# A change to a kernel

A Trainium2 kernel in raw Bass. Each change is traced through the code before it is run; then its result is given, and at the end why.

## The inputs

From the reference program:

~~~python
D_MODEL = 1024
BATCH = 1
SEQ = 512
DEPTH = 2
HEAD_DIM = 64
N_GROUP_HEADS = 4
GROUP_WIDTH = N_GROUP_HEADS * HEAD_DIM
MIX_WIDTH = 4 * GROUP_WIDTH
MLA_Q_RANK = 256
MLA_KV_RANK = 128
MLA_NOPE = 64
MLA_ROPE = 32
MLA_V = 64
SWA_KV_HEADS = 2
SWA_WINDOW = 128
IDX_HEADS = 8
IDX_DIM = 32
DSA_TOPK = 256
FOX_HEADS = 4
D_FF = 4 * D_MODEL
ROPE_THETA = 10000.0
Q_BLOCK = 128
EPS = 1e-6
IN_SPLITS = (
    MLA_Q_RANK, MLA_KV_RANK, MLA_ROPE,
    GROUP_WIDTH, SWA_KV_HEADS * HEAD_DIM, SWA_KV_HEADS * HEAD_DIM,
    GROUP_WIDTH, GROUP_WIDTH, GROUP_WIDTH, IDX_HEADS * IDX_DIM, IDX_DIM, IDX_HEADS,
    GROUP_WIDTH, GROUP_WIDTH, GROUP_WIDTH, FOX_HEADS,
)
IN_WIDTH = sum(IN_SPLITS)
DEPTH_2 = 1
DN_HEADS = 8
DN_DK = 128
DN_DV = 128
DN_QK_WIDTH = DN_HEADS * DN_DK
DN_WIDTH = DN_HEADS * DN_DV
CONV_K = 4
CHUNK = 64
DIL_CONFIGS = ((128, 1), (512, 4), (2048, 16))
HEADS_PER_GROUP = 4
ATTN_HEADS = HEADS_PER_GROUP * len(DIL_CONFIGS)
ATTN_HEAD_DIM = 64
def setup_inputs(seed=0):
    out = dict(first_inputs(seed))
    for name, value in second_inputs(seed + 1).items():
        if name != "x":
            out[name + "_2"] = value
    return out
def setup_inputs(seed=0):
    import zlib
    import numpy as np
    out = dict(_drawn_inputs(seed))
    spreads = {}
    factors = {'mla_q_norm': 8.0,
     'mla_kv_norm': 5.834,
     'swa_sinks': 8.0,
     'fox_b_f': 2.816,
     'norm_w_2': 6.739,
     'ada_b_2': 7.878,
     'a_log_2': 2.984,
     'dn_norm_w_2': 8.0,
     'final_norm_w_2': 2.79}
    for name, (base, spread) in spreads.items():
        noise = np.random.default_rng([zlib.crc32(name.encode()), seed]).standard_normal(out[name].shape)
        drawn = base * np.exp(spread * noise) if base else spread * noise
        out[name] = __import__('jax').numpy.asarray(drawn.astype(out[name].dtype))
    for name, factor in factors.items():
        out[name] = (out[name] * factor).astype(out[name].dtype)
    return out
~~~

## The kernel

This version passes the check below. Parts that the changes do not touch are left out, as marked.

~~~python
import itertools
from contextlib import ExitStack, contextmanager
import numpy as np
import concourse.bass as bass
from concourse import mybir
F32 = mybir.dt.float32
F32R = mybir.dt.float32r
BF16 = mybir.dt.bfloat16
ACT = mybir.ActivationFunctionType
ALU = mybir.AluOpType
AX_X = mybir.AxisListType.X
P = 128
S = 512
D = 1024
T = S // P
KD = D // P
# ... lines 17 to 31 left out
VALUES_W = V_MLA + 256
# ... lines 33 to 40 left out
SPLIT_RING = 3
SLOT = 1056
PAIR_SLOT = 1088
# ... lines 44 to 51 left out
    for _ in range(n):
        pe.matmul(bank[:, 0:P], ident_half[:], ident_half[:], start=True, stop=True)
class WeightRing:
    def __init__(self, nc, ctx):
        self.buf = ctx.enter_context(nc.sbuf_tensor("weight_ring", [P, RING, SLOT], F32))
        self.pairs = ctx.enter_context(nc.sbuf_tensor("weight_pairs", [P, SPLIT_RING, 2, PAIR_SLOT], F32R))
        self.landed = [ctx.enter_context(nc.semaphore(f"weights_landed_{i}")) for i in range(RING)]
        self.rounded = ctx.enter_context(nc.semaphore("weights_rounded"))
        self.split = ctx.enter_context(nc.semaphore("weights_split"))
        self.items_done = ctx.enter_context(nc.semaphore("items_done"))
# ... lines 62 to 72 left out
    def send(self, sp, end):
        self.send_up_to(sp, min(len(self.items), RING + (end - 1 + SPLIT_RING if end else 0)))
# ... lines 75 to 85 left out
    def high(self, act, using):
        while self.n_high < min(len(self.items), using + SPLIT_RING):
            i, n = self.n_high, self.size(self.n_high)
            act.wait_ge(self.landed[i % RING], self.goal[i])
            if i >= SPLIT_RING:
                act.wait_ge(self.items_done, i - SPLIT_RING + 1)
            act.activation(self.pairs[:, i % SPLIT_RING, 0, 0:n], self.buf[:, i % RING, 0:n],
                           ACT.Copy).then_inc(self.rounded, 1)
            self.n_high += 1
    def low(self, dve, using):
        while self.n_low < min(len(self.items), using + SPLIT_RING):
            i, n = self.n_low, self.size(self.n_low)
            dve.wait_ge(self.rounded, i + 1)
            dve.tensor_tensor(self.pairs[:, i % SPLIT_RING, 1, 0:n], self.buf[:, i % RING, 0:n],
                              self.pairs[:, i % SPLIT_RING, 0, 0:n].bitcast(F32), ALU.subtract).then_inc(self.split, 1)
            self.n_low += 1
    def take(self, pe):
        i = self.taken
        self.taken += 1
        pe.wait_ge(self.split, i + 1)
        return [self.pairs[:, i % SPLIT_RING, j, 0:self.size(i)].rearrange("p (k c) -> p k c", k=self.chunks(i))
                for j in (0, 1)]
    def used(self, last_matmul):
        last_matmul.then_inc(self.items_done, 1)
    def sems(self):
        return self.landed + [self.rounded, self.split, self.items_done]
def product(pe, out, lhs, rhs, start, stop):
    pe.matmul(out, lhs[0], rhs[0], start=start, stop=False)
    pe.matmul(out, lhs[0], rhs[1], start=False, stop=False)
    return pe.matmul(out, lhs[1], rhs[0], start=False, stop=stop)
@contextmanager
def stage(nc, names):
    with ExitStack() as ctx:
        sems = [ctx.enter_context(nc.semaphore(n)) for n in names.split()]
        yield sems
        clear(nc, sems)
class Part:
    def __init__(self, nc, ctx):
        self.nc, self.ctx, self.block, self.made = nc, ctx, None, []
    def sems(self, prefix, names):
        made = [self.ctx.enter_context(self.nc.semaphore(f"{prefix}_{n}")) for n in names.split()]
        self.made += made
        return made
# ... lines 129 to 136 left out
def clear(nc, sems):
    nums = sorted(s.num for s in sems)
    starts = [n for n in nums if n - 1 not in nums]
    for start in starts:
        end = start
        while end in nums:
# ... lines 143 to 152 left out
    for side, (high, low) in enumerate(((0, 1), (2, 3))):
# ... lines 154 to 160 left out
def opening(part, nc, sb, psum, weights, x, operand, small, a):
    ident = sb("ident", [P, P])
    ones = sb("ones", [P, P])
    causal = sb("causal", [P, S])
    gate_forms = sb("gate_forms", [P, 8])
    form_rows = nc.inline_tensor(gate_columns(), name="gate_columns")
    ident_half = sb("ident_half", [P, P], BF16)
# ... lines 168 to 178 left out
    with ExitStack() as ctx:
        early = ctx.enter_context(nc.sbuf_tensor("early_root", [P, 1], F32))
        window = ctx.enter_context(nc.sbuf_tensor("window", [P, 2 * P], F32))
# ... lines 182 to 185 left out
        sems, block = part.sems("opening", TAIL_SEMS + " filled cleared masked formed gains_landed vectors_landed others_landed "
                                "vectors_turned stored halved sinks_turned x_landed_0 x_landed_1 x_landed_2 x_landed_3"), part.block
        filled, cleared, masked, formed, gains_landed, vectors_landed, others_landed, vectors_turned, stored, halved = sems[-15:-5]
# ... lines 189 to 288 left out
        def _(pool):
            own = Chain(pool, masked)
            pool.wait_ge(filled, 1)
            own(pool.affine_select(out=ident[:], in_=ident[:], compare_op=ALU.not_equal, fill=1.0, base=0,
                                   pattern=[[-1, P]], channel_multiplier=1))
            pool.wait_ge(filled, 4)
            own(pool.affine_select(out=causal[:], in_=causal[:], compare_op=ALU.is_ge, fill=MASKED, base=S - P,
                                   pattern=[[-1, S]], channel_multiplier=1))
            own(pool.affine_select(out=window[:], in_=window[:], compare_op=ALU.is_ge, fill=MASKED, base=P,
                                   pattern=[[-1, 2 * P]], channel_multiplier=1))
            own(pool.affine_select(out=window[:], in_=window[:], compare_op=ALU.is_gt, fill=MASKED, base=0,
                                   pattern=[[1, 2 * P]], channel_multiplier=-1))
# ... lines 301 to 303 left out
TAIL_SEMS = ("gain_landed tile_done summed gated squared totalled rooted renormed squared_again rooted_again scaled turned "
             "high_rows low_rows tail_own")
class Norm:
    def __init__(self, psum, x, weights, ident, eps, small, work, operand, sems, again=None, ident_half=None):
        self.ident_half = ident_half
        self.SLOTS, self.TURNS = work.shape[1] - 1, 2
        self.psum, self.x, self.weights, self.ident, self.eps = psum, x, weights, ident, eps
        self.rows, self.gain, self.operand = work[:, 0:self.SLOTS, :], work[:, self.SLOTS, :], operand
# ... lines 312 to 385 left out
    def high(self, act, t):
        for b in range(2):
            act.wait_ge(self.turned, 2 * t + b + 1)
            out = self.operand[:, 4 * b:4 * b + 4, 0, t * P:(t + 1) * P]
            if self.again is None:
                act.activation(out, self.bank(t, b), ACT.Copy).then_inc(self.high_rows, 1)
                continue
            for k in range(4):
                copy = act.activation(out[:, k, :], self.bank(t, b)[:, k, :], ACT.Identity,
                                      bias=self.again[1][:, 4 * b + k:4 * b + k + 1])
            copy.then_inc(self.high_rows, 1)
    def low(self, dve, t):
        for b in range(2):
            dve.wait_ge(self.high_rows, 2 * t + b + 1)
            out, high = (self.operand[:, 4 * b:4 * b + 4, j, t * P:(t + 1) * P] for j in (1, 0))
            if self.again is None:
                dve.tensor_tensor(out, self.bank(t, b), high.bitcast(F32), ALU.subtract).then_inc(self.low_rows, 1)
                continue
            for k in range(4):
                rest = dve.scalar_tensor_tensor(out=out[:, k, :], in0=self.bank(t, b)[:, k, :],
                                                scalar=self.again[1][:, 4 * b + k:4 * b + k + 1],
                                                in1=high[:, k, :].bitcast(F32), op0=ALU.add, op1=ALU.subtract)
            rest.then_inc(self.low_rows, 1)
class Residual(Norm):
    def products(self, pe, start, lhs, chunks, per_half, written=None, freed=None, between=None):
        psum, weights = self.psum, self.weights
        if freed is not None:
            pe.wait_ge(*freed[0])
        product_by_tokens(pe, psum, 0, weights, lhs, per_half, chunks, written)
        if freed is not None:
            pe.wait_ge(*freed[1])
        self.second_half(pe, lhs, chunks, per_half, between)
    def second_half(self, pe, lhs, chunks, per_half, between=None):
        psum, weights = self.psum, self.weights
# ... lines 420 to 449 left out
    def add(self, dve, c, t, end, gate=None):
# ... lines 451 to 454 left out
        else:
            dve.wait_ge(self.weights.items_done, end)
        cols = slice(c * 512, (c + 1) * 512)
        prod = self.psum[:, 4 * c + t, :]
        if gate is not None:
# ... lines 460 to 463 left out
            dve.tensor_tensor(buf[:, n % 2, :], prod, row[:, cols], ALU.mult).then_inc(self.gated, 1)
            dve.wait_ge(self.gated, n + 1)
# ... lines 466 to 471 left out
    def finish_dve(self, dve, start, per_half, gate=None, between=None):
        weights, end = self.weights, start + 2 * per_half
# ... lines 474 to 494 left out
    def finish_act(self, act, start, per_half):
        weights, end = self.weights, start + 2 * per_half
# ... lines 497 to 509 left out
        if self.operand is not None:
            weights.high(act, end - SPLIT_RING + 1)
            self.high(act, T - 1)
class Job:
    def __init__(self, scores, width, mask, scale, values, sink=None, sinks=None):
        self.scores, self.width, self.mask, self.scale = scores, width, mask, scale
        self.values, self.sink, self.sinks = values, sink, sinks
# ... lines 517 to 530 stand in the diff
    @block.tensor
    def _(pe):
        def scores(p):
            pair = (2 * p, 2 * p + 1)
            if freed is not None and p < len(freed[1]):
                pe.wait_ge(freed[0], freed[1][p])
            for j in pair:
                if j >= SB:
                    pe.wait_ge(powered, j - SB + 1)
            for i in range(len(jobs[2 * p].scores)):
                for j in pair:
                    lhs, rhs = jobs[j].scores[i]
                    pe.matmul(psum[:, j % SB, 0:jobs[j].width], lhs, rhs, start=(i == 0), stop=False)
            for j in pair:
                first = jobs[j].width - jobs[j].mask.shape[1]
                pe.matmul(psum[:, j % SB, first:jobs[j].width], ident_half[:], jobs[j].mask, start=False,
                          stop=True).then_inc(scored, 1)
        def turn(p):
            for j in (2 * p, 2 * p + 1):
                pe.wait_ge(normed, j + 1)
# ... lines 551 to 587 stand in the diff
                for sem, count_needed in values_ready:
                    pe.wait_ge(sem, count_needed)
            if 0 <= p - VALUES < pairs and (p - VALUES) % 2:
                values(p - VALUES - 1)
                values(p - VALUES)
            if p == TURN:
                for sem, count_needed in turns_ready:
                    pe.wait_ge(sem, count_needed)
            if 0 <= p - TURN < pairs:
# ... lines 597 to 602 stand in the diff
        def largest(j):
            dve.wait_ge(scored, j + 1)
            dve.tensor_reduce(stats[:, 4, j:j + 1], psum[:, j % SB, 0:jobs[j].width], AX_X, ALU.max).then_inc(found, 1)
        def shift(j):
            job = jobs[j]
            dve.wait_ge(found, j + 1)
            if job.sink is None:
                dve.tensor_scalar(stats[:, 0, j:j + 1], stats[:, 4, j:j + 1], -job.scale, None,
# ... lines 611 to 614 left out
        def shift_sinks(p):
            js = slice(2 * p, 2 * p + 2)
            dve.wait_ge(shifted, 2 * p + 2)
            dve.tensor_tensor(stats[:, 3, js], stats[:, 0, js], jobs[2 * p].sinks, ALU.subtract).then_inc(sink_shifted, 1)
        def copy(p):
            j = 2 * p + 1
            w = jobs[j].width
            dve.wait_ge(turned, j + 1)
            if p >= 2:
                dve.wait_ge(valued, j - 3)
            dve.tensor_copy(probs_t[:, j % 4, 0:w], psum[:, TB + 1, 0:w]).then_inc(copied_dve, 1)
        def invert(p):
            js = slice(2 * p, 2 * p + 2)
            dve.wait_ge(powered, 2 * p + 2)
            total = stats[:, 1, js]
            if p in with_sinks:
                dve.wait_ge(sink_powered, with_sinks.index(p) + 1)
                own(dve.tensor_tensor(stats[:, 4, js], total, stats[:, 3, js], ALU.add))
                total = stats[:, 4, js]
            dve.reciprocal(stats[:, 2, js], total).then_inc(inverted, 1)
# ... lines 635 to 641 stand in the diff
            nonlocal n_besides
            for _ in range(times):
                if n_besides < count and n_besides * (needed - 1) < count * (p + 1):
                    if n_besides:
                        dve.wait_ge(besides_done, n_besides)
# ... lines 647 to 650 left out
        for p in range(pairs + STORE + 1):
# ... lines 652 to 662 left out
            if 0 <= p - 1 < pairs:
                invert(p - 1)
            if p == HOLD and held is not None:
                finish_woven(held["dve"])
            if p == HOLD + T and held is not None:
# ... lines 668 to 675 stand in the diff
            js = slice(2 * p, 2 * p + 2)
            act.wait_ge(sink_shifted, with_sinks.index(p) + 1)
            act.activation(stats[:, 3, js], stats[:, 3, js], ACT.Exp).then_inc(sink_powered, 1)
        def power(j):
            job = jobs[j]
# ... lines 681 to 683 left out
            act.activation(probs[:, j % PB, 0:job.width], psum[:, j % SB, 0:job.width], ACT.Exp,
                           bias=stats[:, 0, j:j + 1], scale=job.scale,
                           accum_out=stats[:, 1, j:j + 1]).then_inc(powered, 1)
        def copy(j):
            w = jobs[j].width
            act.wait_ge(turned, j + 1)
# ... lines 690 to 701 stand in the diff
            if p < pairs:
                power(2 * p)
                power(2 * p + 1)
                if p in with_sinks:
                    power_sinks(p)
            if p == HOLD and held is not None:
# ... lines 708 to 715 stand in the diff
            for sem, count_needed in ready[T]:
                pool.wait_ge(sem, count_needed)
        for j in range(n):
            pool.wait_ge(inverted, j // 2 + 1)
            rows = probs[:, j % PB, 0:jobs[j].width]
            pool.tensor_scalar(rows, rows, stats[:, 2, j:j + 1], None, ALU.mult).then_inc(normed, 1)
ATTENTION_SEMS = ("scored found shifted powered inverted normed turned copied_act copied_dve valued stored stored_low "
                  "dve_own besides_done sink_shifted sink_powered")
def product_by_tokens(pe, psum, bank, weights, lhs, n_items, chunks, written=None, k=0):
    for i in range(n_items):
        w = weights.take(pe)
        for kk in range(w[0].shape[1]):
# ... lines 728 to 736 left out
def product_by_channels(pe, psum, banks, weights, pair, chunks, written=None, ready=(), between=None):
    k = 0
    for i in range(2):
        w = weights.take(pe)
        n = w[0].shape[1]
        if ready:
            pe.wait_ge(*ready[i])
        for h, bank in enumerate(banks):
# ... lines 745 to 755 left out
def rows(w, k0, kk, c0, c1):
# ... lines 757 to 763 left out
class OutputProducts:
    SLOTS = 3
    HALF = D // 2
    def __init__(self, part, prefix, psum, x, weights, ident, eps, small, gain, scaled, junk, lhs, operand, per_half):
        self.per_half, self.weights, self.lhs, self.psum, self.x = per_half, weights, lhs, psum, x
        self.block, self.ident, self.gain, self.scaled_rows, self.junk = part.block, ident, gain, scaled, junk
# ... lines 770 to 772 left out
        (self.gain_landed, self.tile_done, self.summed, self.scaled, self.squared, self.turned, self.high_rows,
         self.low_rows, self.mean_own) = part.sems(prefix, OUT_SEMS)
# ... lines 775 to 793 left out
    def fill(self, stored_low, banks_freed):
# ... lines 795 to 812 left out
        weights, k = self.weights, 0
# ... lines 814 to 839 left out
    def high(self, act, c, t):
        act.wait_ge(self.turned, T * c + t + 1)
        act.activation(self.operand[:, 4 * c:4 * c + 4, 0, t * P:(t + 1) * P], self.bank(c, t), ACT.Copy).then_inc(self.high_rows, 1)
    def low(self, dve, c, t):
        dve.wait_ge(self.high_rows, T * c + t + 1)
        out, high = (self.operand[:, 4 * c:4 * c + 4, j, t * P:(t + 1) * P] for j in (1, 0))
        dve.tensor_tensor(out, self.bank(c, t), high.bitcast(F32), ALU.subtract).then_inc(self.low_rows, 1)
# ... lines 847 to 867 left out
    def rest(self, rows_read, gain_row):
        start, per_half, weights = self.start, self.per_half, self.weights
        end = start + 2 * per_half
        @self.block.sync
        def _(sp):
            weights.send(sp, start + 1)
            sp.wait_ge(*rows_read)
            sp.dma_start(self.gain, gain_row.to_broadcast([P, D])).then_inc(self.gain_landed, 16)
            weights.send(sp, end - 1)
            sp.wait_ge(self.gain_landed, 16)
        @self.block.tensor
        def _(pe):
            finish_woven(self.first)
            self.second_half(pe)
# ... lines 882 to 935 left out
def layers(nc, psum, x, operand, weights, consts, vectors, plans, small, besides_last, a, first, opened, begin):
    ident, ones, causal, (ident_half, causal_half, window), gate_forms, eps = consts
    all_gains, all_sinks, all_forget_bias = vectors
    table_rows = nc.inline_tensor(tables(), name="position_tables")
    for l, (_, n_out, n_down) in enumerate(plans):
        lay = ExitStack()
        def sb(name, shape, ctx=lay, dtype=F32):
            return ctx.enter_context(nc.sbuf_tensor(f"{name}_{l}", shape, dtype))
# ... lines 944 to 947 left out
        with opened if l == 0 else ExitStack() as whole:
            layer = first if l == 0 else whole.enter_context(part(nc))
            with ExitStack() as mix:
                values = sb("values", [P, T, VALUES_W], mix)
# ... lines 952 to 960 left out
                with ExitStack() as ctx:
                    n_selected, held, scores_ready, turns_ready, values_ready, picked = front(
# ... lines 963 to 970 left out
                with ExitStack() as ctx:
                    jobs = layer_jobs(turned, values, gates, kept, causal_half, window, sinks)
                    n_jobs = len(jobs)
                    stores = [(pair[:, 0, :], lambda bank: bank, pair[:, 1, :]) for pair in lhs]
                    sems = layer.sems(f"mix_{l}", ATTENTION_SEMS)
                    scored, powered, stored_low = sems[0], sems[3], sems[11]
# ... lines 977 to 979 left out
                    probs_t = sb("probs_t", [P, 4, S], ctx)
                    sb("kept_free", [P, T * LATENT_W + TABLE_W - 4 * S], ctx)
                    attention(layer.block, psum, jobs, stores, ident, ident_half, sb("probs", [P, 8, S], ctx), probs_t,
                              sb("stats", [P, 5, n_jobs], ctx), sems,
# ... lines 984 to 987 left out
            besides = besides_last() if last else (None, None)
# ... lines 989 to 1005 left out
class Modulation:
    LAG, SLOTS = 2, 3
# ... lines 1008 to 1013 left out
    def send(self, sp):
        i = self.n_sent
        if i < self.count:
            k, part = i // 3, i % 3
            if i >= self.SLOTS:
                sp.wait_ge(self.added, i - self.SLOTS + 1)
            sp.dma_start(self.buf[:, i % self.SLOTS, :],
                         self.ada[k * P:(k + 1) * P, part * D:(part + 1) * D]).then_inc(self.landed[i % self.SLOTS], 16)
            self.n_sent += 1
# ... lines 1023 to 1036 left out
class UpProjection:
    B = 3
    def __init__(self, psum, weights, turned_x, hidden, n, work, start, sems, summed=None):
        self.summed = summed
        self.psum, self.weights, self.turned_x, self.hidden, self.n, self.start = psum, weights, turned_x, hidden, n, start
        flat = work[:].rearrange("p r d -> p (r d)").rearrange("p (b s) -> p b s", s=S)
        self.relu, self.square = flat[:, 0:self.B], flat[:, self.B:2 * self.B]
        self.rectified, self.squared, self.rounded, self.low = sems
    def products(self, pe, ready=(), between=None):
        for f in range(0, self.n, 2):
            if f >= 8:
                pe.wait_ge(self.rectified, f - 6)
            elif self.summed is not None and f % 4 == 0:
                pe.wait_ge(self.summed, f + 4)
            product_by_channels(pe, self.psum, (f % 8, f % 8 + 1), self.weights, self.turned_x, KD, None,
                                () if f else ready, None if f else between)
# ... lines 1053 to 1056 left out
        weights, B = self.weights, self.B
# ... lines 1058 to 1068 left out
    def rest(self, dve, f):
        dve.wait_ge(self.rounded, f + 1)
        dve.tensor_tensor(self.hidden[:, f, 1, :], self.square[:, f % self.B, :], self.hidden[:, f, 0, :].bitcast(F32),
                          ALU.subtract).then_inc(self.low, 1)
# ... lines 1073 to 1086 left out
def mlp(part, prefix, output, psum, x, weights, operand, hidden, n, work, per_half, ident, ident_half, eps, small, gain_row,
        besides=(None, None)):
# ... lines 1089 to 1092 left out
    end = down + 2 * per_half
# ... lines 1094 to 1096 left out
    sems, block, input_ready = part.sems(prefix, names), part.block, (output.low_rows, 2 * T)
    rectified_1, squared_1, high_1, low_1, summed_1, masked = sems[n_tail:n_tail + 6]
    rectified, squares_done, high, low, biases_landed, rows_ready, columns_ready, bias_own = sems[-8:]
# ... lines 1100 to 1103 left out
        _, masks = besides[0]
# ... lines 1105 to 1136 left out
        def _(pool):
            pool.wait_ge(*input_ready)
            masks(pool, Chain(pool, masked))
# ... lines 1140 to 1170 left out
    def _(pe):
        up_1.products(pe, ((output.low_rows, T), input_ready), output.last_turn)
        for c in range(2):
            pe.wait_ge(rectified_1, n - 4 + 4 * c)
            product_by_tokens(pe, psum, 4 * c, weights, hidden, per_half, n, low_1)
        up.products(pe)
        tail.products(pe, down, hidden, n, per_half, low, ((rectified, n - 4), (rectified, n)), rows_between)
    @block.scalar
    def _(act):
        up_1.rectify(act)
        for i in range(first_down, second):
            weights.high(act, i)
        up.rectify(act)
        tail.finish_act(act, down, per_half)
# ... lines 1185 to 1244 left out
def front(part, prefix, psum, weights, operand, turned, values, lat, gates, chosen, gains, forget_bias, gate_forms, small, ident, ident_half, causal,
# ... lines 1246 to 1275 left out
    sems, block, held = part.sems(prefix, names), part.block, {}
# ... lines 1277 to 1318 left out
        woven(order, dense=dense())
# ... lines 1320 to 1645 left out
    turns_ready = ((tokens_stored, 2 * T + T // 2),)
    values_ready = ((stored_dve, T - T // 2), (values_stored, 2))
# ... lines 1648 to 1660 left out
    jobs = []
    for group in JOB_ORDER:
        for pair in range(2):
# ... lines 1664 to 1702 left out
H = 8
# ... lines 1704 to 1707 left out
GROUPS = 3
# ... lines 1709 to 1732 left out
def convolved_heads(nc, psum, weights, turned_x, q_t, k_t, v_t, k_tok, v_tok, decay, decay_pair, pick_head, beta_t, tok_cols, last_decay, conv_cols,
                    head_vecs, ident, ident_half, work, end, keep):
    before, sums_of_taps, squares, soft, sigmoids, scratch = work
# ... lines 1736 to 1741 left out
    NB, ROWS, TB = 4, 6, (4, 5, 7)
# ... lines 1743 to 1757 left out
        def _(sp):
            sp.dma_start(x_kept[:], x[:]).then_inc(x_stored, 16)
            weights.send(sp, end)
            sp.wait_ge(x_stored, 16)
# ... lines 1762 to 1969 left out
def woven(order, held=None, **programs):
# ... lines 1971 to 1976 left out
def finish_woven(program):
    for _ in program:
        pass
SIZE = 32
BLOCKS = S // SIZE
# ... lines 1982 to 1994 left out
def delta(nc, psum, weights, turned_x, spilled, staging, q_t, k_t, k_tok, v_tok, decay_pair, pick_head, beta_t, tok_cols, last_decay,
# ... lines 1996 to 2001 left out
    NH = H
    NB = P // SIZE
    READ, OUT, ADDED, DENSE, SLOTS = 3, 4, 5, 6, 3
    start = weights.taken
    pairs = n_dense // 2
# ... lines 2007 to 2022 left out
    with stage(nc, "beta_out beta_in formed argued decayed exp_ready lower_ready attn_ready q_decayed blocks_out "
# ... lines 2024 to 2033 left out
        def _(sp):
# ... lines 2035 to 2058 left out
            def back():
                first, rest = slice(0, NB * NH), slice(NB * NH, BLOCKS * NH)
# ... lines 2061 to 2286 left out
        def _(dve):
# ... lines 2288 to 2344 left out
            def scan():
                for i in range(N):
                    t, g = i // G, i % G
                    c = slice(HG * P * g, HG * P * (g + 1))
                    if t:
                        dve.wait_ge(read_state, i - 1)
                        dve.tensor_tensor(v_tok[:, t, c], v_tok[:, t, c], psum[:, READ, :], ALU.subtract).then_inc(u_ready, 1)
                    yield
                    dve.wait_ge(products, i + 1)
# ... lines 2354 to 2373 left out
        def _(pool):
# ... lines 2375 to 2400 left out
                pool.wait_ge(k_ready, i + 1)
                pool.tensor_tensor(kk, kk, spread(tok_cols[:, 3, t, hs], 2, P), ALU.mult).then_inc(k_decayed, 1)
            for i in range(N):
                decay_queries(i)
            for i in range(N):
# ... lines 2406 to 2435 stand in the diff
    return view.rearrange("p (s r) -> p r s", r=DILATION[group])
def in_order(view, group):
    if group == 0:
        return view
    return view.rearrange("p (r s) -> p r s", r=DILATION[group])
def second_items(w_in, w_proj_a, w_proj_b, w_out):
    one = lambda w: w.rearrange("o r c -> (o r) c")
    win, wa, wb, wout = (one(w) for w in (w_in, w_proj_a, w_proj_b, w_out))
    KB = wb.shape[0] // P
# ... lines 2445 to 2452 left out
def second_part(nc, psum, x, turned_x, weights, consts, vectors, masks, plan, small, out, a):
    ident, ones, causal, (ident_half, causal_half, window), gate_forms, eps = consts
    cols, conv_cols, head_vecs, gate_row, silu_c = vectors
    decay_mask, level_masks, window_incl_half, residues_half = masks
    _, n_conv, n_out, KB = plan
    n_conv += weights.taken
    with ExitStack() as all2:
        def sb(name, shape, ctx=all2, dtype=F32):
            return ctx.enter_context(nc.sbuf_tensor(name, shape, dtype))
# ... lines 2462 to 2482 left out
                                    (sb("before", [P, 3, S + 3], c2), sb("tap_sums", [P, 2, S], c2), [b[:, i, :] for b in (sb("squares", [P, 2, S], c2),
                                      x[:, 3, :].rearrange("p (i s) -> p i s", i=2)) for i in range(2)],
                                     sb("soft", [H, 2, S], c2), sb("sigmoids", [2 * H, S], c2)[:],
                                     (x[0:H, 0, :].rearrange("p (a s) -> p a s", a=2), x[0:H, 2, 0:4 * T], x[0:H, 1, 0:S],
                                      x[0:H, 1, S:2 * S])), n_conv, (x, x_kept))
# ... lines 2488 to 2499 left out
        merged = scratch
        with ExitStack() as ctx:
            y_pair = sb("y_pair", [P, KD, 2, S], ctx, F32R)
            q = sb("q_dilated", [P, KB, S], ctx)
            stats = sb("stats_2", [P, 5, 2 * GROUPS * 2 * T], ctx)
            y = x[:].rearrange("p t d -> p (t d)").rearrange("p (c s) -> p c s", s=S)[:, 0:KB, :]
            k = k_t[:, 0:KB, :]
            v = q_t.rearrange("p c s -> p (c s)")[:, 0:T * KB * P].rearrange("p (t c) -> p t c", t=T)
            with part(nc) as merge:
# ... lines 2509 to 2518 stand in the diff
                        merge, scores_done, powers_done, scores_turned, psum, weights, turned_x, q_t, k, spilled[2 * H:2 * H + KB], y, y_pair,
                        stats, q[0:4, 0:GROUPS, :], q[0:4, GROUPS:GROUPS + 2, :], sb("lse_pair", [36, GROUPS, S], c2, F32R)[:],
                        sb("pair", [36, 2, P], c2, F32R)[:], ident, KB)
                merged_and_last_products(
                    merge, gate_stored, banks_weighed, y_low, z_weighted, psum, weights, y_pair, KB, q_t, merged, turned_x, x,
# ... lines 2524 to 2527 left out
def projected_and_gated(part, psum, weights, operand, o_tok, z, y_pair, gate_a, junk, spilled, cols, ident, o_stats, v_t, q, k, v, C):
    base = weights.taken
    pairs = 3 * C // 2
# ... lines 2531 to 2535 left out
    (z_landed, gate_landed, stored, o_squared, o_mean, o_root, o_own, o_scaled, z_ready, turned, gated, high, low, v_turned,
     v_stored, gate_ready) = part.sems("heads", "z_landed gate_landed stored o_squared o_mean o_root o_own o_scaled z_ready "
                                       "turned gated high low v_turned v_stored gate_ready")
    block = part.block
    @block.sync
    def _(sp):
        sp.dma_start(z, spilled[0:H].rearrange("c p s -> p c s")).then_inc(z_landed, 16)
        def dense():
            for d in range(2 * pairs):
                weights.send(sp, base + d + 1)
                if d == 12:
                    sp.wait_ge(turned, H)
                    sp.dma_start(gate_a, spilled[H:2 * H].rearrange("c p s -> p c s")).then_inc(gate_landed, 16)
                yield
        woven(order, dense=dense())
    @block.tensor
    def _(pe):
        def dense():
            for p in range(pairs):
                if p >= 2:
                    pe.wait_ge(stored, 2 * (p - 1))
# ... lines 2557 to 2565 left out
        def gated_steps():
            for _ in range(4):
                yield
            for half in range(2):
                if half == 0:
                    pe.wait_ge(o_scaled, T)
                for h in range(4 * half, 4 * half + 4):
                    if half:
                        pe.wait_ge(gated, h - 3)
# ... lines 2575 to 2591 left out
        woven(order, dense=dense(), gated=gated_steps())
    @block.scalar
    def _(act):
# ... lines 2595 to 2607 left out
        def gated_steps():
# ... lines 2609 to 2622 left out
            for half in range(2):
                yield
                for h in range(4 * half, 4 * half + 4):
                    act.wait_ge(gated, h + 1)
                    act.activation(y_pair[:, h, 0, :], z[:, h, :], ACT.Copy).then_inc(high, 1)
                yield
            act.wait_ge(low, H)
            for c in range(C):
# ... lines 2631 to 2633 left out
                act.activation(v[:, :, c * P:(c + 1) * P], psum[:, 4 + c % 4, :].rearrange("p (t c) -> p t c", t=T),
                               ACT.Copy).then_inc(v_stored, 1)
            yield
            act.wait_ge(gate_landed, 16)
            for h in range(H):
                act.activation(gate_a[:, h, :], gate_a[:, h, :], ACT.Sigmoid).then_inc(gate_ready, 1)
            yield
        woven(order, dense=dense(), gated=gated_steps())
    @block.vector
    def _(dve):
# ... lines 2644 to 2648 left out
        def gated_steps():
# ... lines 2650 to 2660 left out
            for half in range(2):
                for h in range(4 * half, 4 * half + 4):
                    dve.wait_ge(turned, h + 1)
                    dve.wait_ge(z_ready, h + 1)
                    dve.scalar_tensor_tensor(out=z[:, h, :], in0=psum[:, 4 + h % 4, :], scalar=cols[:, 40:41],
                                             in1=z[:, h, :], op0=ALU.mult, op1=ALU.mult).then_inc(gated, 1)
                yield
                for h in range(4 * half, 4 * half + 4):
                    dve.wait_ge(high, h + 1)
                    dve.tensor_tensor(y_pair[:, h, 1, :], z[:, h, :], y_pair[:, h, 0, :].bitcast(F32),
                                      ALU.subtract).then_inc(low, 1)
# ... lines 2672 to 2678 stand in the diff
            for b, i in itertools.product(range(T), (2 * pair, 2 * pair + 1)):
                c = 2 * g + i // 2
                r = 64 * (i % 2)
                blocks = [b] if g else list(range(max(b - 1, 0), b + 1))
                w = len(blocks) * P
                keys = slice(blocks[0] * P, (b + 1) * P)
                mask = (window_incl[:, 2 * P - w:2 * P], causal[:], residues[:])[g]
                jobs.append(Job([(q[r:r + 64, c, b * P:(b + 1) * P], k[r:r + 64, c, keys])], w, mask, 64 ** -0.5,
                                [v[:, kb, c * P + r:c * P + r + 64] for kb in blocks]))
    stores = [(permuted(y[:, c, :], c // 2), lambda bank, g=c // 2: in_order(bank, g), None)
              for c in range(C)]
# ... lines 2690 to 2696 stand in the diff
def gate_and_merge_weights(part, scores_done, powers_done, scores_turned, psum, weights, operand, gate_b, z, spilled_z, y, y_pair, stats, lse, top, lse_pair, pair, ident, C):
    base = weights.taken
    order = GATE_ORDER
    (z_landed, stored, logged, z_ready, weighted, turned, dve_own, summed_lse, lse_high, zeroed, powered, spread_done, weighed, high,
     low) = part.sems("merge", "z_landed stored logged z_ready weighted turned dve_own summed_lse lse_high zeroed powered spread_done "
                      "weighed high low")
    block = part.block
    @block.sync
    def _(sp):
        sp.wait_ge(*scores_done)
        sp.dma_start(z, spilled_z.rearrange("c p s -> p c s")).then_inc(z_landed, 16)
        weights.send(sp, base + KD)
        sp.wait_ge(z_landed, 16)
    @block.tensor
    def _(pe):
        def dense():
            for p in range(KD // 2):
                if p == 0:
                    pe.wait_ge(*powers_done)
                if p >= 2:
                    pe.wait_ge(stored, 2 * (p - 1))
# ... lines 2718 to 2726 left out
        def merge():
# ... lines 2728 to 2753 left out
        woven(order, dense=dense(), merge=merge())
    @block.scalar
    def _(act):
# ... lines 2757 to 2766 left out
        def merge():
# ... lines 2768 to 2786 left out
        woven(order, dense=dense(), merge=merge())
    @block.vector
    def _(dve):
# ... lines 2790 to 2794 left out
        def merge():
# ... lines 2796 to 2824 left out
            def rest(c):
                dve.wait_ge(high, c + 1)
                dve.tensor_tensor(y_pair[:, c, 1, :], y[:, c, :], y_pair[:, c, 0, :].bitcast(F32),
                                  ALU.subtract).then_inc(low, 1)
# ... lines 2829 to 2838 left out
        woven(order, dense=dense(), merge=merge())
    @block.gpsimd
    def _(pool):
        pool.wait_ge(*scores_turned)
        pool.memset(pair.bitcast(F32), 0.0).then_inc(zeroed, 1)
        pool.memset(lse_pair.bitcast(F32), 0.0).then_inc(zeroed, 1)
        for c in range(C):
            pool.wait_ge(z_ready, c + 1)
            pool.tensor_tensor(y[:, c, :], y[:, c, :], z[:, c, :], ALU.mult).then_inc(weighted, 1)
    return stored, weighed, low, weighted
def merged_and_last_products(part, gate_stored, banks_weighed, y_low, z_weighted, psum, weights, y_pair, C, gate_b, merged, operand, x, x_kept, ident, eps, small, work, per_half,
# ... lines 2850 to 2852 left out
    sems = part.sems("last", TAIL_SEMS + " x_landed gate_taken merged_done high low out_landed")
    block = part.block
    x_landed, gate_taken, merged_done, high, low, out_landed = sems[-6:]
    tail = Residual(psum, x, weights, ident, eps, small, work, None, sems[:-6])
    @block.sync
    def _(sp):
        weights.send(sp, start + 1)
        sp.wait_ge(y_low, C)
        sp.dma_start(x[:], x_kept[:]).then_inc(x_landed, 16)
        weights.send(sp, last)
        sp.wait_ge(z_weighted, C)
        tail.load_gain(sp, gain_row)
        weights.send(sp, last + 2 * per_half)
        for t in range(T):
            sp.wait_ge(tail.scaled, t + 1)
            sp.dma_start(out[0, t * P:(t + 1) * P, :], tail.rows[:, t % T, :]).then_inc(out_landed, 16)
        sp.wait_ge(out_landed, 16 * T)
    @block.tensor
    def _(pe):
        for c in range(0, KD, 2):
            if c < 4:
                pe.wait_ge(gate_stored, 6 + c)
            else:
                pe.wait_ge(banks_weighed, C)
            product_by_channels(pe, psum, (c, c + 1), weights, y_pair, C, y_low if c == 0 else None)
        tail.products(pe, last, operand, KD, per_half, low, ((gate_taken, T), (gate_taken, KD)))
    @block.scalar
    def _(act):
        def round_merged(c):
            act.wait_ge(merged_done, c + 1)
            act.activation(operand[:, c, 0, :], merged[:, c, :], ACT.Copy).then_inc(high, 1)
        for c in range(KD):
            weights.high(act, start + c)
            if c >= 2:
                round_merged(c - 2)
        round_merged(KD - 2)
        round_merged(KD - 1)
        tail.finish_act(act, last, per_half)
    @block.vector
    def _(dve):
        def rest(c):
            dve.wait_ge(high, c + 1)
            dve.tensor_tensor(operand[:, c, 1, :], merged[:, c, :], operand[:, c, 0, :].bitcast(F32),
                              ALU.subtract).then_inc(low, 1)
# ... lines 2897 to 2908 left out
def program(nc, a, out):
    with ExitStack() as ctx:
        def sb(name, shape, dtype=F32, ctx=ctx):
            return ctx.enter_context(nc.sbuf_tensor(name, shape, dtype))
        psum = ctx.enter_context(nc.psum_tensor("psum", [P, 8, 512], F32))
        x = sb("x_stream", [P, T, D])
        weights = WeightRing(nc, ctx)
# ... lines 2916 to 2918 left out
        weights.restart([i for plan in plans for i in plan[0]] + plan_2[0])
# ... lines 2920 to 2933 left out
                return ((modulation, second_masks(*masks, sb("window_incl", [P, 2 * P], ctx=own), sb("residues", [P, P], ctx=own))),
                        (modulation, consts[1], vectors_2[0], modulated, vectors_2[3],
                         (a["ada_b_2"][:, D:2 * D], a["norm_w_2"], a["ada_b_2"][:, 2 * D:3 * D])))
# ... lines 2937 to 2956 left out
~~~

## The check

Each version is built for the chip and then run in the instruction-level simulator with its race detector on. The run must end, and the outputs must be finite and agree with the reference within bounds. A version can fail by a data race, a semaphore race, a deadlock, NaN or inf, wrong values, a read of memory that it has not written, or a refusal by the build. The simulator fills memory that was never written with NaN and refuses most reads of bytes that still belong to an earlier tile.

## Change 1, to the kernel above

~~~diff
--- before.py
+++ after.py
@@ -517,14 +517,16 @@
 RUN = 8
 HOLD, TURN, VALUES, STORE = 1, 3, 4, 8
 def attention(block, psum, jobs, stores, ident, ident_half, probs, probs_t, stats, sems, besides=None, ready={},
-              freed=None, turns_ready=(), values_ready=(), held=None, fill=None):
+              freed=None, turns_ready=(), values_ready=(), held=None, fill=None, dense=None):
     (scored, found, shifted, powered, inverted, normed, turned, copied_act, copied_dve, valued, stored, stored_low,
      dve_own, besides_done, sink_shifted, sink_powered) = sems
     in_pairs = stores[0][2] is not None
-    split_copies = besides is None
+    split_copies, pair_copies = besides is None and dense is None, dense is not None
     n, pairs, runs = len(jobs), len(jobs) // 2, len(jobs) // RUN
     SB, PB = 4, probs.shape[1]
-    TB, OUT = 4, 6
+    TB, OUT, N_OUT = (4, 6, 2) if dense is None else (4, 5, 1)
+    def turned_bank(j, w):
+        return psum[:, TB + j % 2, 0:w] if dense is None else psum[:, TB, S // 2 * (j % 2):S // 2 * (j % 2) + w]
     with_sinks = [p for p in range(pairs) if jobs[2 * p].sinks is not None]
     def at_run(p, lag):
         return (p - lag) // 4 if p >= lag and (p - lag) % 4 == 0 and (p - lag) // 4 < runs else None
@@ -551,37 +553,44 @@
                 if p:
                     if split_copies and j % 2:
                         pe.wait_ge(copied_dve, p)
-                    elif split_copies:
+                    elif split_copies or pair_copies:
                         pe.wait_ge(copied_act, p)
                     else:
                         pe.wait_ge(copied_act, j - 1)
                 for b in range(jobs[j].width // P):
-                    mm = pe.transpose(psum[:, TB + j % 2, b * P:(b + 1) * P],
+                    mm = pe.transpose(turned_bank(j, jobs[j].width)[:, b * P:(b + 1) * P],
                                       probs[:, j % PB, b * P:(b + 1) * P], ident[:])
                 mm.then_inc(turned, 1)
         def values(p):
             run = 2 * p // RUN
-            if run >= 2 and 2 * p % RUN == 0:
-                pe.wait_ge(stored_low if in_pairs else stored, run - 1)
+            if run >= N_OUT and 2 * p % RUN == 0:
+                pe.wait_ge(stored_low if in_pairs else stored, run - N_OUT + 1)
             pair = (2 * p, 2 * p + 1)
             if split_copies:
                 pe.wait_ge(copied_act, p + 1)
                 pe.wait_ge(copied_dve, p + 1)
+            elif pair_copies:
+                pe.wait_ge(copied_act, p + 1)
             else:
                 pe.wait_ge(copied_act, 2 * p + 2)
             tile = slice(P * (p % T), P * (p % T + 1))
             nb = len(jobs[2 * p].values)
             for b in range(nb):
                 for h, j in enumerate(pair):
-                    mm = pe.matmul(psum[64 * h:64 * h + 64, OUT + run % 2, tile], jobs[j].values[b],
+                    mm = pe.matmul(psum[64 * h:64 * h + 64, OUT + run % N_OUT, tile], jobs[j].values[b],
                                    probs_t[:, j % 4, b * P:(b + 1) * P], start=(b == 0), stop=(b == nb - 1))
                     if b == nb - 1:
                         mm.then_inc(valued, 1)
+        slices = None if dense is None else dense["pe"](pe)
+        if dense is not None:
+            next(slices)
         for p in range(pairs + STORE + 1):
             for sem, count_needed in ready.get(p, ()):
                 pe.wait_ge(sem, count_needed)
             if p < pairs:
                 scores(p)
+            if dense is not None:
+                next(slices, None)
             if p == HOLD and held is not None:
                 finish_woven(held["pe"])
             if p == VALUES + 1:
@@ -597,6 +606,8 @@
                 turn(p - TURN)
             if fill is not None and p in range(pairs, pairs + TURN):
                 fill(pe)
+        if dense is not None:
+            finish_woven(slices)
     @block.vector
     def _(dve):
         own = Chain(dve, dve_own)
@@ -635,7 +646,8 @@
         def store_low(run):
             dve.wait_ge(stored, run + 1)
             high, _, low = stores[run]
-            dve.tensor_tensor(low, psum[:, OUT + run % 2, :], high.bitcast(F32), ALU.subtract).then_inc(stored_low, 1)
+            dve.tensor_tensor(low, psum[:, OUT + run % N_OUT, :], high.bitcast(F32), ALU.subtract).then_inc(stored_low, 1)
+        slices = None if dense is None else dense["dve"](dve)
         count, step, needed, picked = besides or (0, None, 0, None)
         n_besides = 0
         def beside(p, times):
@@ -668,8 +680,12 @@
                 held["low"](dve)
             if split_copies and 0 <= p - TURN < pairs:
                 copy(p - TURN)
+            if dense is not None:
+                next(slices, None)
             if in_pairs and at_run(p, STORE) is not None:
                 store_low(at_run(p, STORE))
+        if dense is not None:
+            finish_woven(slices)
     @block.scalar
     def _(act):
         def power_sinks(p):
@@ -690,12 +706,23 @@
             if j >= 4:
                 act.wait_ge(valued, j - 3)
             act.activation(probs_t[:, j % 4, 0:w], psum[:, TB + j % 2, 0:w], ACT.Copy).then_inc(copied_act, 1)
+        def copy_pair(p):
+            j = 2 * p
+            w = jobs[j].width
+            act.wait_ge(turned, j + 2)
+            if p >= 2:
+                act.wait_ge(valued, j - 2)
+            act.activation(probs_t[:, j % 4:j % 4 + 2, 0:w], psum[:, TB, :].rearrange("p (h c) -> p h c", h=2)[:, :, 0:w],
+                           ACT.Copy).then_inc(copied_act, 1)
         def store(run):
             act.wait_ge(valued, RUN * (run + 1))
             out, bank_view, _ = stores[run]
-            act.activation(out, bank_view(psum[:, OUT + run % 2, :]), ACT.Copy).then_inc(stored, 1)
+            act.activation(out, bank_view(psum[:, OUT + run % N_OUT, :]), ACT.Copy).then_inc(stored, 1)
+        slices = None if dense is None else dense["act"](act)
         for p in range(pairs + STORE + 1):
-            if 0 <= p - TURN < pairs:
+            if pair_copies and 0 <= p - TURN < pairs:
+                copy_pair(p - TURN)
+            elif 0 <= p - TURN < pairs:
                 copy(2 * (p - TURN))
                 if not split_copies:
                     copy(2 * (p - TURN) + 1)
@@ -708,8 +735,12 @@
                 finish_woven(held["act"])
             if p == HOLD + T and held is not None:
                 held["high"](act)
+            if dense is not None:
+                next(slices, None)
             if at_run(p, STORE) is not None:
                 store(at_run(p, STORE))
+        if dense is not None:
+            finish_woven(slices)
     @block.gpsimd
     def _(pool):
         if T in ready:
@@ -2406,30 +2437,55 @@
                 operands(i)
 def row_gate_products(part, psum, weights, pair, pair_ready, merged, gate_ready, bank_free):
     start = weights.taken
-    end = start + KD
-    times_done, = part.sems("rows", "times_done")
-    block = part.block
-    @block.sync
+    BANK, SLICES = 6, KD
+    first_done, gated = part.sems("rows", "first_done gated")
+    @part.block.sync
     def _(sp):
-        weights.send(sp, end)
-    @block.tensor
-    def _(pe):
+        weights.send(sp, start + KD)
+    def products(pe):
         pe.wait_ge(*pair_ready)
-        for c in range(0, KD, 2):
-            pe.wait_ge(*bank_free[c // 2])
-            product_by_channels(pe, psum, ((c + 4) % 8, (c + 5) % 8), weights, pair, KD)
-    @block.scalar
-    def _(act):
-        for c in range(KD):
-            weights.high(act, start + c + 1)
-    @block.vector
-    def _(dve):
-        for c in range(KD):
-            weights.low(dve, start + c + 1)
-            dve.wait_ge(weights.items_done, start + 2 * (c // 2) + 2)
+        pe.wait_ge(*bank_free)
+        for p in range(KD // 2):
+            for i in range(2):
+                w = weights.take(pe)
+                for h in range(2):
+                    if i == 0 and p:
+                        pe.wait_ge(gated, 2 * (p - 1) + h + 1)
+                    for kk in range(KD // 2):
+                        k = i * (KD // 2) + kk
+                        mm = product(pe, psum[:, BANK + h, :], [w[j][:, kk, h * P:(h + 1) * P] for j in (0, 1)],
+                                     [pair[:, k, j, :] for j in (0, 1)], start=(k == 0), stop=(k == KD - 1))
+                        if kk == KD // 2 - 1:
+                            if h:
+                                weights.used(mm)
+                            elif i:
+                                mm.then_inc(first_done, 1)
+                        if kk % 2:
+                            yield
+    def high(act):
+        for p in range(KD // 2):
+            for m in range(SLICES):
+                if m % (SLICES // 2) == 0:
+                    weights.high(act, start + 2 * p + 2 * m // SLICES)
+                yield
+    def rest(dve):
+        def gate(c):
             dve.wait_ge(gate_ready, c + 1)
-            dve.tensor_tensor(merged[:, c, :], psum[:, (c + 4) % 8, :], merged[:, c, :], ALU.mult).then_inc(times_done, 1)
-    return times_done
+            dve.tensor_tensor(merged[:, c, :], psum[:, BANK + c % 2, :], merged[:, c, :], ALU.mult).then_inc(gated, 1)
+        for p in range(KD // 2):
+            for m in range(SLICES):
+                if m % (SLICES // 2) == 0:
+                    weights.low(dve, start + 2 * p + 2 * m // SLICES)
+                if m == 1 and p:
+                    dve.wait_ge(weights.items_done, start + 2 * p)
+                    gate(2 * p - 1)
+                if m == 3 * SLICES // 4:
+                    dve.wait_ge(first_done, p + 1)
+                    gate(2 * p)
+                yield
+        dve.wait_ge(weights.items_done, start + KD)
+        gate(KD - 1)
+    return dict(pe=products, act=high, dve=rest)
 def permuted(view, group):
     if group == 0:
         return view
@@ -2509,10 +2565,9 @@
                 stored, v_stored, low, gate_ready = projected_and_gated(
                     merge, psum, weights, turned_x, v_tok, q_t, y_pair, merged, k_t.rearrange("p c s -> p (c s)"), spilled, cols,
                     ident, sb("o_stats", [P, 4, T * H], ctx), y, q, k, v, KB)
-                times_done = row_gate_products(merge, psum, weights, y_pair, (low, H), merged, gate_ready,
-                                               ((v_stored, KB), (v_stored, KB), (stored, 3 * KB), (stored, 3 * KB)))
+                row_gates = row_gate_products(merge, psum, weights, y_pair, (low, H), merged, gate_ready, (v_stored, KB))
                 scores_done, powers_done, scores_turned = dilated_attention(
-                    merge, {0: ((stored, 3 * KB), (v_stored, KB))}, (times_done, (KD - 2, KD)), psum, q, k, v, y, stats, KB,
+                    merge, {0: ((stored, 3 * KB), (v_stored, KB))}, row_gates, psum, q, k, v, y, stats, KB,
                     window_incl_half, causal_half, residues_half, ident, ident_half, sb)
                 with ExitStack() as c2:
                     gate_stored, banks_weighed, y_low, z_weighted = gate_and_merge_weights(
@@ -2672,7 +2727,7 @@
                 yield
         woven(order, dense=dense(), gated=gated_steps())
     return stored, v_stored, low, gate_ready
-def dilated_attention(part, ready, freed, psum, q, k, v, y, stats, C, window_incl, causal, residues, ident, ident_half, sb):
+def dilated_attention(part, ready, dense, psum, q, k, v, y, stats, C, window_incl, causal, residues, ident, ident_half, sb):
     jobs = []
     for g in range(GROUPS):
         for pair in range(2):
@@ -2690,7 +2745,7 @@
     sems = part.sems("dilated", ATTENTION_SEMS)
     with ExitStack() as c2:
         attention(part.block, psum, jobs, stores, ident, ident_half, sb("probs2", [P, 8, 2 * P], c2),
-                  sb("probs_t2", [P, 4, 2 * P], c2), stats, sems, None, ready, freed)
+                  sb("probs_t2", [P, 4, 2 * P], c2), stats, sems, None, ready, dense=dense)
     scored, powered, turned = sems[0], sems[3], sems[6]
     return (scored, len(jobs)), (powered, len(jobs)), (turned, len(jobs))
 GATE_ORDER = "dense merge dense merge dense merge dense merge dense merge dense merge dense merge dense".split()
~~~

### Trace

1. The hunks in order.
 - `attention` gains `dense`; `split_copies, pair_copies`; `TB, OUT, N_OUT` become 4, 5, 1 with `dense`; `turned_bank` puts two jobs in halves of bank 4.
 - `turn`, `values`: the waits on `copied_act`, the output bank `OUT + run % N_OUT`, the wait on `stored`, and slices of a generator on PE.
 - Vector: `store_low` bank, generator slices. Scalar: `copy_pair`, `store` bank, generator slices.
 - `row_gate_products` returns three generators and uses banks 6 and 7, with `first_done` and `gated`.
 - `second_part` and `dilated_attention`: `row_gates` replaces `times_done`; `freed` goes.

2. Shapes in the dilated call. `probs_t2` is [P, 4, 256], so widths reach 256. Group 0 has widths 128 (b=0) and 256; groups 1 and 2 have 128. `S // 2` = 256, so job j odd occupies columns 256 to 256+w of bank 4. In `copy_pair`, the view of `psum[:, TB, :]` is [P, 2, 512/2] cut to w; the output is `probs_t[:, j%4:j%4+2, 0:w]`. With j = 2p, j%4 is 0 or 2. Both jobs of a pair share b, hence w. ScalarE reads PSUM and writes SBUF fp32, which is legal.

3. Turn and copy handshake. At p=0 there is no wait on `copied_act`; jobs 0 and 1 are transposed, `turned` 1, 2. `copy_pair(0)` waits `turned` 2, then raises `copied_act` to 1. `turn(1)` waits `copied_act` 1. Since all PE writes of a pair precede `turned` 2p+2 and the next pair waits for the copy, bank 4 never has PE and ScalarE together. A transpose of fp32 into half a bank clears the bits but nothing accumulates there. Closed.

4. Reuse of `probs_t`. `copy_pair(p)` for p=2 writes slots 0, 1, last read by the values of jobs 0 and 1. It waits `valued` >= j-2 = 2, which is jobs 0 and 1 done. For p=11 it waits 20, jobs up to 19, covering slots 18%4=2 and 19%4=3. `valued` increments per job at its last block, on matmuls that finish in order. Closed by `act.wait_ge(valued, j - 2)`.

5. Number of jobs: 3 groups × 2 pairs × T=4 × 2 = 48, so 24 pairs, 6 runs (RUN 8, four pairs each). `stores` has C=KB entries, c from 0 to 5, matching six.

6. Output bank. `run >= 1 and 2p % 8 == 0` waits `stored` >= run. For run 1, `values(4)` is called in PE iteration where `(p - VALUES) % 2` holds: p-4 = 5, so p=9 calls values(4), values(5). Scalar's `store(0)` is at `at_run(p, 8)`: p=8. Scalar store(0) waits `valued` 8, from values(0..3), issued at PE p=5 and 7. So store(0) at scalar p=8, before scalar p=9. Does scalar reach p=8's store? In it first come copy_pair(5) and power(16), power(17). `copy_pair(5)` waits `turned` 12, from turn(5) at PE p=8, and `valued` 8, from PE p=7. turn(5) waits `copied_act` 5 from copy_pair(4), scalar p=7, needing `valued` 6, PE p=7, where values(2), values(3) run before turn(4) in the same iteration. Scalar p=7 copy_pair(4) needs `turned` 10 from turn(4) at PE p=7. Fine. Power(16) needs `scored` 17, PE p=8. So PE p=9 waits only for scalar p=8. PE p=8 `scores(8)` waits `powered` 14 (j=17, 17-4+1), from scalar p=6. No cycle. Run 5: values(20) at PE p=25 waits `stored` 5, store(4) at scalar p=24. Fine.

7. The last copy/values ordering: copy_pair(p-3) at scalar p; values(p-5),(p-4) at odd p-4. copy_pair(q) waits `valued` 2q-2, that is values(q-2) done. For even q, scalar p = q+3; values(q-2) is the first of an odd-ended pair (q-2, q-1), called at PE p = q-1+4 = q+3. It waits in values(q-1) for `copied_act` q, from copy_pair(q-1), scalar p=q+2. Then turn(q) in the same PE iteration follows values. Good. For odd q, values(q-2) is at PE q+2. Good.

8. Generator on PE. `next(slices)` before the loop runs to the first yield: waits pair_ready (low, H) and v_stored, then takes weight item `start`. Yields: per i, h, kk odd: 4 kk → 2 yields each; per item 4, per p 8, total 32 (KD=8). Item count 8, each of width SLOT 1056 ≥ 4 chunks × 256 = 1024. The old `product_by_channels` also took two items per channel pair, banks two, so 8 items with h slices of P. Consistent. The loop has pairs+STORE+1 = 33 trips, so PE covers the generator: 1 + 31 nexts.

9. Weight pipeline on scalar. Slice m=0: `high(start + 2p)`, m=4: `high(start + 2p + 1)`. `2 * m // SLICES` at m=4 is 1. `high(using)` rounds items below using + 3, waiting `items_done` >= i-2. At p=0,m=0 items up to start+2, whose last waits items_done start. Item start+3 at m=4, trip 4, waits items_done start+1: PE item `start` is done after h=1's last kk, which is segment 4. Segment 1 runs before the loop, 2 on trip 0, 3 on trip 1, and segment 4 on trip 2 (the matmul precedes its yield). So scalar trip 4 waits for PE trip 2. Generally item start+n finishes on PE trip 4n+2, and scalar trip 4n+4 needs it. The old code called `high(start + c + 1)`, one ahead; whether items start+1 and start+2 were already converted does not matter, as the function catches up.

10. Does PE wait ahead? Item start+3 is taken in segment 13, PE trip 11, needing `split` start+4: scalar trip 4, vector `low` trip 4. Vector trip 4 lies before anything later. Last item start+7: PE trip 27 needs scalar trip 20. `high(start + KD - 1)` at p=3,m=4 reaches start+9, two items beyond start+8. Those need `landed` of items start+8, start+9 and `items_done` start+6, start+7. At trip 28 on scalar: i=start+9 needs items_done start+7, item start+6 done on PE trip 26. Good. The DMA side is a question: `weights.send(sp, start + KD)` sends up to RING + start + 8 - 1 + 3 = RING + start + 10 items, so start+9 is sent if ring waits allow. The lines of `send_up_to` are left out; a slot reuse wait on conversion of an item RING earlier would be satisfied, since items ≤ start+9 cover it. The old `send(sp, end)` is the same value and its `high(start + 8)` reached start+10. The next part, `gate_and_merge_weights`, starts `base = weights.taken`.

11. That raises a question: when is `weights.taken` read? PE code for the row gate products now runs inside `attention`, at `@part.block.tensor` decoration. `projected_and_gated` and `row_gate_products` read `weights.taken` as `base` and `start` when called; `attention` is called before `gate_and_merge_weights`, and its generator takes 8 items at trace time if the block runs functions immediately. The existing code reads `start = weights.taken` in this same style, so functions run on decoration; the order of sections matches. `start` in the generators is a closure value. Closed.

12. Vector gates. Trip m=1, p≥1: items_done ≥ start+2p, then gate(2p-1) reads bank 7. m=6: first_done ≥ p+1, gate(2p) reads bank 6. `first_done` increments at i=1,h=0 last: segment 8p+6, PE trip 8p+4. Vector trip 8p+6. Item start+2p-1 finishes segment 8p, PE trip 8p-2; vector trip 8p+1. `gated` order: c=0,1,2,..., since gate(2p) precedes gate(2p+1). PE at p≥1, i=0, h: waits gated 2(p-1)+h+1: p=1,h=0: 1; segment 9, PE trip 7, gate 0 on vector trip 6. h=1: waits 2, segment 11, PE trip 9, gate(1) on vector trip 9 (p=1,m=1).

13. That last equality needs the lag tested. PE trip 9 runs scores(9), next(slices) (waits gated 2), values(4), values(5), turn(6). Vector trip 9 before its `next`: largest/shift for trip 9 (lines left out) need `scored` 20, issued by PE scores(9) before the slice. invert(8) needs `powered` 18, scalar trip 8. Scalar trip 8's power(17) follows copy_pair(5), needing `turned` 12, PE trip 8. Scalar trip 8 power needs `shifted` 18, vector trip 8. So vector reaches its slice. There gate(1) waits items_done start+2, PE trip 6. No cycle, as the slice sits after `scores` on PE. If vector's omitted lines handle trip p's largest, they need only `scored` 2p+2. For p=3: PE segment 27, trip 25, gated 6; gate(5) at vector trip 25; fine with scores over.

14. PE trip 7 waits gated 1 from vector trip 6, whose gate needs first_done 1, PE trip 4. `gate_ready` 1 comes from scalar in the earlier `projected_and_gated`, complete in order. Scalar trip waits: `high` at trip 8 waits items_done start+2, trip 6. `low` waits `rounded` at vector trip 8: scalar trip 8's high, which follows copy_pair(5) (PE trip 8: turn(5)) and power(16), power(17). PE trip 8 turn(5) comes after the PE slice, segment 10, which waits nothing new. turn(5) needs `normed` 12, Pool on `inverted` 6, vector trip 6. Scalar's power(17) needs `shifted`, vector trip 8 ahead of its slice. So vector trip 8 waits PE trip 8, and PE trip 9 waits vector 9. PE trip 8 waits vector ≤ 7. Trip 7: PE segment 9 also takes item start+2, `split` start+3, vector trip 0 low. Vector trip 0 waits scalar trip 0's high, which follows power(0), power(1), needing scored 2 and shifted 2.

15. Before the loop, PE must take item `start`: needs `split` start+1. In old code, the previous part's vector `low` calls may have run ahead by SPLIT_RING. If not, item `start` would be split by the vector's trip 0 slice, after `largest(0)` waits `scored` 1, issued by PE scores(0), which is after the pre-loop slice: a cycle. `projected_and_gated` works on items base..start-1; its lines for high are left out. The analogous part calls `weights.high(act, start + c)` with `using` = last item giving start+SPLIT_RING-1, so the last call, using = start-1, converts items to start+1. Any call at the last item's use covers `start`, because `using + SPLIT_RING` exceeds it even for using = start-2. PE's own take of the last item start-1 already needs a call with using ≥ start-3; only that weakest call would leave `start` unsplit. The calls there stand on unprinted lines.

16. Bank hand-over on entry. Scores use banks 0–3, guarded by ready {0: stored 3·KB, v_stored KB}. Bank 4 and 5: `v` banks 4 + c%4, freed by v_stored KB, waited before the first slice and again at p=0. The PE write to 6 and 7 follows `bank_free`. `low` ≥ H lies after all gated reads of 4–7.

17. Bank hand-over on exit. `gate_and_merge_weights` PE starts with `powers_done` (powered 48) and its dense pairs' banks are on omitted lines. Before, attention used 4–7 too: turns in 4, 5, outputs 6, 7; now turns 4, output 5, row gates 6, 7. The merge part's PE may rely on waits chosen for the old map. Its dense pairs for p<2 wait only powers_done, so they lie in banks 0–3 with `stored` for reuse. PE queue order covers PE writes; the last readers of 4–7 are copy_pair(23) (bank 4), store(5) (bank 5), vector gate(6) (bank 6) and vector gate(7) (bank 7, in trip 32's `next(slices, None)`). Later use of 4–7 in `merge()` depends on what vector makes there, first from `stats`, so vector's gate(7) precedes in vector queue order the vector instructions feeding it. The waits themselves are unprinted.

18. SBUF aliasing: `merged` is `scratch`, `gate_a` in the first call. `gate(c)` writes merged in place after `gate_ready` c+1. y_pair is read by row gates while attention writes `y`; different buffers. The next part writes y_pair: `rest(c)` in merge waits `high`, and scalar's high there writes `y_pair[:, c, 0, :]`. Old code had row products earlier in PE order than scores. Now PE reads y_pair through its trip 30. The scalar write must follow those reads: scalar waits for `weighed`, which vector raises after the merge matmuls (PE, later than all slices). `z_landed` DMA: `z` is q_t there, sent after `scores_done` (scored 48). q_t is `z` in the first call, whose last read there precedes `low`. Aliased v is q_t too: `v = q_t.rearrange(...)[:, 0:T * KB * P]`, 4·6·128 = 3072 floats.

19. The argument `gate_b` of `gate_and_merge_weights` receives `q_t`, and `z` receives `k = k_t[:, 0:KB, :]`. So the DMA writes k after the scores are done; k is read only by scores. Gate_b is written by scalar after attention in order; its readers are values (v). Scalar's store(5) waited valued 48, so v's reads are done. Both stay ordered by printed waits. The `lse_pair`/`pair` Pool memsets wait `scores_turned`; `lse` lies in q's memory, unaffected: q is read by scores before `turned` 48.

20. `probs2`, `probs_t2` memory is released at the exit of `c2` and then reused for `lse_pair` and `pair` (36 partitions). Here the change matters: `pool.memset(pair...)` waits `turned` 48, so the transposes' reads of probs2 are done. Sizes: probs2 is 8·256·4 = 8192 bytes; `lse_pair` GROUPS·512·4 = 6144 bytes plus `pair` 2·128·4 = 1024, total 7168, inside probs2's 8192. The values' reads of probs_t2 lie beyond. Closed.

21. Race-detector view of gate's write to `merged` and DMA/other readers: the old consumer `merged_done` is on vector, same engine but needing a wait. In-place read of `merged[:, c, :]` by vector in the last part comes with PE bank waits: the PE there first waits gate_stored. For c=7, vector's gate(7) increments `gated` to 8, and nobody waits for `gated` 7 or 8: PE's last wait is p=3,h=1, gated 6. Formerly `freed` (times_done, (KD - 2, KD)) made PE wait for all eight at scores(1), so every later PE-derived event carried them. Now are PE writes to banks 6 and 7 in later parts ordered after gate(6) and gate(7), both vector reads of PSUM? And the read of merged[:, 7] by the last part's vector instruction?

22. Same-engine vector order: ScalarE/VectorE queues are FIFO, but the Trainium skill's VectorE page says a read after write on the same engine needs a semaphore. A later vector instruction whose semaphore is waited for does imply completion of earlier ones in a FIFO engine, to the detector if it treats completion as in order. Merge has many such: `low`, waited by PE with `y_low` C, comes from vector's `rest` after gate(7). PE in the last part waits y_low, its matmul raises a semaphore, vector waits it before reading merged. For PE writes of banks 6, 7 in merge or dense: dense p=3 waits `stored` 4. In `merged_and_last_products`, c=0,2 waits `gate_stored` 6+c and c≥4 waits `banks_weighed`, which matches dense in banks (2p)%4-like or 0..7: `gate_stored` 8 before c=2 (banks 2, 3), 6 before c=0. So dense's last pairs sit in banks 0,1 (stored 6, pair 2) and 2,3 (stored 8, pair 3): dense alternates in banks 0–3, and merge uses 4–7, freed by banks_weighed. Merge's PE products use lse_pair, made by vector and scalar (`summed_lse`, `lse_high`, `dve_own`) after vector's gate(7) in FIFO. Thus banks 6, 7 are rewritten only after a vector instruction later than gate(7) has signalled.

23. Weighing. Nothing printed yields a certain failure. The riskiest new access is PE's reuse of banks 6 and 7 against the vector gates, closed in the loop by `pe.wait_ge(gated, 2 * (p - 1) + h + 1)` and afterwards by vector order through merge. The slice schedule has no cycle in the printed loops; the unprinted weight lead on entry and merge's first waits remain the residual doubt. The forecast is a pass.

Verdict before the run: it passes the check (chance of passing: 70 in 100).

### Result

The version passed the check. It also gave the right result on a Trainium2 chip.

## Why change 1 passed

A near version failed with a data race:

~~~text
PsumBankConflict: PSUM bank conflict (core 0): Activation READ(psum) and the earlier PE WRITE(psum) both use PSUM bank 4, partitions 0-31, and nothing orders them: the earlier instruction is PE instruction #8504 and engine Activation is only synchronized with PE instructions through #8503.
Prior Instruction I-17982 :  PE Matmult wait:S[dilated_normed]>=2 out=[dt.float32@psum_set+2304:[[4096, 128], [1, 128]]] in=[dt.float32@ident_set:[[128, 128], [1, 128]], dt.float32@probs2_set+256:[[2048, 128], [1, 128]]] start_tensor_calc=True stop_tensor_calc=True is_transpose=True tile_size=(128, 128) tile_position=(0, 0)  update:S[dilated_turned]++1
[cut]
~~~

From that version to this one (the hunks that bear on the fault; 5 others are left out):

~~~diff
--- before.py
+++ after.py
@@ -522,5 +522,5 @@
      dve_own, besides_done, sink_shifted, sink_powered) = sems
     in_pairs = stores[0][2] is not None
-    split_copies = besides is None
+    split_copies, pair_copies = besides is None and dense is None, dense is not None
     n, pairs, runs = len(jobs), len(jobs) // 2, len(jobs) // RUN
     SB, PB = 4, probs.shape[1]
@@ -703,5 +706,13 @@
             if j >= 4:
                 act.wait_ge(valued, j - 3)
-            act.activation(probs_t[:, j % 4, 0:w], turned_bank(j, w), ACT.Copy).then_inc(copied_act, 1)
+            act.activation(probs_t[:, j % 4, 0:w], psum[:, TB + j % 2, 0:w], ACT.Copy).then_inc(copied_act, 1)
+        def copy_pair(p):
+            j = 2 * p
+            w = jobs[j].width
+            act.wait_ge(turned, j + 2)
+            if p >= 2:
+                act.wait_ge(valued, j - 2)
+            act.activation(probs_t[:, j % 4:j % 4 + 2, 0:w], psum[:, TB, :].rearrange("p (h c) -> p h c", h=2)[:, :, 0:w],
+                           ACT.Copy).then_inc(copied_act, 1)
         def store(run):
             act.wait_ge(valued, RUN * (run + 1))
@@ -710,5 +721,7 @@
         slices = None if dense is None else dense["act"](act)
         for p in range(pairs + STORE + 1):
-            if 0 <= p - TURN < pairs:
+            if pair_copies and 0 <= p - TURN < pairs:
+                copy_pair(p - TURN)
+            elif 0 <= p - TURN < pairs:
                 copy(2 * (p - TURN))
                 if not split_copies:
~~~

With `dense`, the transposes of both jobs of a pair go into bank 4: job `2p` in columns 0 up, job `2p+1` in columns 256 up. The PSUM page decides the case: two engines may not touch one bank and quadrant together, even at disjoint columns.

`copy_pair` keeps to this. It waits `act.wait_ge(turned, j + 2)`, so the transposes of both jobs are complete before ScalarE reads. `turn(p)` waits `copied_act` >= `p` before PE writes the bank again.

The near version still split the copies, and `copy(2 * p)` waited only `turned` >= `j + 1`. Its message shows this at `p` = 0. The PE write is a transpose at `psum_set+2304`, which is 4·512 + 256, job 1's half of bank 4. It reads `probs2_set+256` after `dilated_normed` >= 2. Activation was ordered only through #8503, likely job 0's transpose. The `copy_pair` hunk and the loop that calls it supply the missing wait. `split_copies` becoming false with `dense` also removes VectorE's copy from that bank.

Banks 6 and 7 are guarded inside the slices by `gated`, `first_done` and `items_done`. Five hunks between the two versions are left out above, so what else differs is not shown here.

The trace in hindsight. The forecast was right. Step 3 decided it: both PE writes precede `turned` 2p+2, and the next pair waits for the copy. Step 23 ranked banks 6 and 7 as riskier, while the neighbouring failure was in bank 4.

Step 10, "two items beyond start+8": start+9 is two beyond start+7, the part's last item. Step 15, "giving start+SPLIT_RING-1": with `using` = start-1 the last item is start+1, as the same step then says. Step 18, "`z` is q_t there": the merge call passes `k`, which step 19 puts right.

Steps 10, 13, 15, 17 and 22 leaned on left-out lines. The pass settles the doubts about entry weights and the simulator's ordering at the exit from banks 6 and 7; the chip run adds a right result.

To carry over. When two tiles that had a PSUM bank each are packed into halves of one bank, check that every reader waits for the last PE write to the whole bank, that readers on two engines are ordered against each other, and that PE waits for every reader before the next pair.
